# A change to a kernel

A Trainium2 kernel in Tile. Each change is traced through the code before it is run; then its result is given, and at the end why.

## The inputs

From the reference program:

~~~python
D_MODEL = 1024
BATCH = 1
SEQ = 128
DEPTH = 4
DEC_BATCH = 1
DEC_SEQ = 256
PAST_LEN = 128
GRID_W = 64
N_MIXERS = 3
N_MLA = (DEPTH + 2) // 3
N_HGRN = (DEPTH + 1) // 3
N_SWA = DEPTH // 3
MLA_HEADS = 8
MLA_Q_LORA = 512
MLA_KV_LORA = 256
MLA_NOPE_DIM = 128
MLA_ROPE_DIM = 64
MLA_V_DIM = 128
MLA_SCALE = (MLA_NOPE_DIM + MLA_ROPE_DIM) ** -0.5
HG_HEADS = 8
HG_DK = D_MODEL // HG_HEADS
HG_DV = D_MODEL // HG_HEADS
HG_CHUNK = 32
SWA_HEADS = 16
SWA_KV_HEADS = 4
SWA_GROUP = SWA_HEADS // SWA_KV_HEADS
SWA_HEAD_DIM = 64
SWA_WINDOW = 128
SWA_BLOCK = 128
SWA_SCALE = SWA_HEAD_DIM ** -0.5
D_FF = -(-8 * D_MODEL // (3 * 256)) * 256
Q_BLOCK = 128
ROPE_BASE = 10000.0
NORM_EPS = 1e-6
NEG_INF = -1e30
kernel_name = 'hybrid_dit_mla_hgrn2_swa_step'
F32 = jnp.float32
~~~

The reference program's inputs, by name, type and shape:

~~~text
x_prompt: float32 [1, 128, 1024]
x_sample: float32 [1, 256, 1024]
cache_mla_ckv: float32 [1, 2, 128, 256]
cache_mla_krope: float32 [1, 2, 128, 64]
state_hgrn: float32 [1, 1, 2, 8, 128, 128]
cache_swa_k: float32 [1, 1, 128, 4, 64]
cache_swa_v: float32 [1, 1, 128, 4, 64]
c: float32 [1, 1024]
c_ctx: float32 [1024]
ada_w: float32 [4, 1024, 6144]
ada_b: float32 [4, 6144]
norm_mix: float32 [4, 1024]
norm_ffn: float32 [4, 1024]
ffn_w_gate: float32 [4, 1024, 2816]
ffn_w_up: float32 [4, 1024, 2816]
ffn_w_down: float32 [4, 2816, 1024]
final_norm: float32 [1024]
mla_w_dq: float32 [2, 1024, 512]
mla_q_norm: float32 [2, 512]
mla_w_uq: float32 [2, 512, 1536]
mla_w_dkv: float32 [2, 1024, 320]
mla_kv_norm: float32 [2, 256]
mla_w_uk: float32 [2, 256, 1024]
mla_w_uv: float32 [2, 256, 1024]
mla_w_o: float32 [2, 1024, 1024]
hg_w_q: float32 [1, 1024, 1024]
hg_w_f: float32 [1, 2, 1024, 1024]
hg_w_i: float32 [1, 1024, 1024]
hg_w_g: float32 [1, 1024, 1024]
hg_o_norm: float32 [1, 128]
hg_w_o: float32 [1, 1024, 1024]
hg_lb_logits: float32 [2, 4, 1024]
swa_w_q: float32 [1, 1024, 1024]
swa_w_k: float32 [1, 1024, 256]
swa_w_v: float32 [1, 1024, 256]
swa_w_o: float32 [1, 1024, 1024]
swa_sink: float32 [1, 16]
~~~

## The kernel

This version passes the check below. Parts that the changes do not touch are left out, as marked.

~~~python
from contextlib import ExitStack, contextmanager
import ml_dtypes
import numpy as np
import concourse.bacc as _bacc
import concourse.bass as bass
import concourse.tile as tile
from concourse import mybir
from concourse.bass_utils import run_bass_kernel_spmd
F32 = mybir.dt.float32
F32R = mybir.dt.float32r
BF16 = mybir.dt.bfloat16
I32 = mybir.dt.int32
AF = mybir.ActivationFunctionType
ALU = mybir.AluOpType
AX = mybir.AxisListType
PSUM = bass.MemoryType.PSUM
P = 128
D = 1024
KD = 8
T = 384
TB = 386
NC = 128
DEPTH = 4
NFF = 22
EPS = 1e-6
GRID_W = 64
MLA_SCALE = 192 ** -0.5
SWA_SCALE = 64 ** -0.5
GROUPS = ((0, 0, NC), (1, NC, T))
SWAP16 = list(range(16, 32)) + list(range(16))
FEED = 0.5
WB = 3
RB = 5
LAG = 1
C_GAIN = 0
C_QN = 72
C_KVN = 80
C_ON = 84
C_SINK = 85
C_LB = 101
C_ADAB = 165
C_CC = 357
C_N = 373
def build(nc, tc, ia, oa, layers=range(DEPTH)):
    with ExitStack() as top:
        _build(nc, tc, ia, oa, layers, top)
def _build(nc, tc, ia, oa, layers, top):
    V, S, G, TE, SP = nc.vector, nc.scalar, nc.gpsimd, nc.tensor, nc.sync
    const = top.enter_context(tc.tile_pool(name="const", bufs=1))
    wp = top.enter_context(tc.tile_pool(name="wp", bufs=1))
    hp = top.enter_context(tc.tile_pool(name="hp", bufs=1))
    tp = top.enter_context(tc.tile_pool(name="tp", bufs=2))
    pacc = top.enter_context(tc.tile_pool(name="pacc", bufs=2, space=PSUM))
    patt = top.enter_context(tc.tile_pool(name="patt", bufs=3, space=PSUM))
    pmis = top.enter_context(tc.tile_pool(name="pmis", bufs=1, space=PSUM))
    def acc():
        return pacc.tile([P, 512], F32, tag="acc", name="acc")
    def scp():
        return patt.tile([P, 512], F32, tag="sc", name="scps")
    def ttp():
        return patt.tile([P, 512], F32, tag="tt", name="ttps", bufs=2)
    def misp():
        return pmis.tile([P, 512], F32, tag="mis", name="misps")
    rot = [0]
    def acc6():
        rot[0] += 1
        return (acc, scp)[rot[0] % 2]()
    cst = const.tile([P, C_N], F32, name="cst")
    SP.dma_start(out=cst, in_=ia["cst"])
    xT = const.tile([P, KD, T], F32, name="xT")
    ident = const.tile([P, 128], F32, name="ident")
    gains = cst[:, C_GAIN:C_QN].rearrange("p (a k) -> p a k", k=8)
    epst = const.tile([P, 1], F32, name="epst")
    V.memset(epst, EPS)
    ones = {}
    for n in (1024, 512, 256, 128):
        ones[n] = const.tile([P, P], F32, name=f"ones{n}")
        G.memset(ones[n], 1.0 / n)
    cond = const.tile([P, 8, 32], F32, name="cond")
    V.memset(cond, 0.0)
    last_silu = [S.activation(out=cond[:, :, 0:2], in_=cst[:, C_CC:C_CC + 16].rearrange("p (k v) -> p k v", v=2),
                              func=AF.Silu)]
    cbc = const.tile([P, 2, 1024], F32, name="cbc")
    def ln_exp():
        with tc.issue_after(last_silu[0].ins):
            S.preload_act_table_set("natural_log_exp_and_others")
    feed = []
    extra = []
    started = []
    credit = [0.0, 0.0]
    def wsplit(src, cols):
        raw = wp.tile([P, 1024], F32, tag="raw", name="raw", bufs=RB)
        d = SP.dma_start(out=raw[:, :cols], in_=src)
        hi = wp.tile([P, 1024], F32R, tag="whi", name="whi", bufs=WB)
        lo = wp.tile([P, 1024], F32R, tag="wlo", name="wlo", bufs=WB)
        a = S.activation(out=hi[:, :cols], in_=raw[:, :cols], func=AF.Copy)
        b = V.tensor_tensor(out=lo[:, :cols], in0=raw[:, :cols], in1=hi[:, :cols].bitcast(F32), op=ALU.subtract)
        credit[0] += credit[1]
        start = credit[0] >= 1.0 and feed
        if start:
            credit[0] -= 1.0
        ada_tick(bool(start), d.ins, a.ins, b.ins)
        return hi, lo
    def mm3(out, ah, al, bh, bl, start, stop):
        TE.matmul(out, lhsT=ah, rhs=bh, start=start, stop=False)
        TE.matmul(out, lhsT=ah, rhs=bl, start=False, stop=False)
        TE.matmul(out, lhsT=al, rhs=bh, start=False, stop=stop)
    def gemm(ps, w, n, xh, xl, k0=0, off=0, start=True, stop=True):
        hi, lo = w
        for k in range(n):
            c = slice(off + k * 128, off + (k + 1) * 128)
            mm3(ps, hi[:, c], lo[:, c], xh[:, k0 + k], xl[:, k0 + k],
                start and k == 0, stop and k == n - 1)
    def rstd_of(sumsq, n, r):
        ps = misp()[:, :T]
        for i, q in enumerate(sumsq):
            TE.matmul(ps, lhsT=ones[n], rhs=q, start=i == 0, stop=i == len(sumsq) - 1)
        y = tp.tile([P, T], F32, tag="rsy", name="rsy", bufs=1)
        t = tp.tile([P, T], F32, tag="rst", name="rst", bufs=1)
        S.activation(out=r, in_=ps, func=AF.Ln, bias=epst)
        S.activation(out=y, in_=r, func=AF.Exp, scale=-0.5)
        V.tensor_tensor(out=t, in0=y, in1=y, op=ALU.mult)
        V.scalar_tensor_tensor(out=t, in0=ps, scalar=EPS, in1=t, op0=ALU.add, op1=ALU.mult)
        V.tensor_scalar(out=t, in0=t, scalar1=-0.5, scalar2=1.5, op0=ALU.mult, op1=ALU.add)
        V.tensor_tensor(out=r, in0=y, in1=t, op=ALU.mult)
        return r
    class SumSq:
        def __init__(self, tag, count, split=False):
            self.t = tp.tile([P, T], F32, tag="ss" + tag, name="ss" + tag, bufs=1)
            self.n = 0
            self.count = count
            self.split = split
            self.parts = [self.t]
        def add(self, src, bias=None):
            q = self.t if self.n == 0 else tp.tile([P, T], F32, tag="sq", name="sq")
            if bias is None:
                S.activation(out=q, in_=src, func=AF.Square)
            else:
                for v, c0, c1 in GROUPS:
                    S.activation(out=q[:, c0:c1], in_=src[:, c0:c1], func=AF.Square, bias=bias[:, v:v + 1])
            self.n += 1
            if self.n == self.count and self.split:
                self.parts.append(q)
            elif self.n > 1:
                V.tensor_tensor(out=self.t, in0=self.t, in1=q, op=ALU.add)
    mods = {}
    def mod_of(L):
        if L not in mods:
            mods[L] = const.tile([P, 6, 8, 2], F32, tag="mod", name="mod", bufs=2)
        return mods[L]
    def ada_pe(L, g, tag, bufs):
        mod = mod_of(L)
        ps = ttp()
        for k in range(8):
            if g == 0 and k in (2, 4):
                SP.dma_start(out=xT[:, 2 * k - 4:2 * k], in_=ia["xT"][:, 2 * k - 4:2 * k])
            for hf in range(2):
                raw = wp.tile([P, 1024], F32, tag=tag, name="araw", bufs=bufs)
                c0 = g * 2048 + hf * 1024
                SP.dma_start(out=raw, in_=ia["ada0"][k * 128:(k + 1) * 128, c0:c0 + 1024])
                for c2 in range(2):
                    ct = hf * 2 + c2
                    TE.matmul(ps[32 * ct:32 * ct + 32, :], lhsT=cond[:, k, :],
                              rhs=raw[:, c2 * 512:(c2 + 1) * 512], start=k == 0, stop=k == 7,
                              tile_position=(0, 32 * ct))
        sb = wp.tile([P, 1024], F32, tag=tag, name="adasb", bufs=bufs)[:, 0:512]
        S.activation(out=sb, in_=ps, func=AF.Copy)
        pt = misp()
        for j in range(4):
            TE.transpose(pt[:, j * 128:(j + 1) * 128], sb[:, j * 128:(j + 1) * 128], ident)
        src = pt.rearrange("p (j c v) -> p c j v", j=4, v=32)[:, :, :, 0:2]
        dst = mod[:, 2 * g:2 * g + 2].rearrange("p s (c j) v -> p (s c) j v", j=4)
        b0 = C_ADAB + L * 48 + g * 16
        bias = cst[:, b0:b0 + 16].rearrange("p (c j) -> p c j", j=4).unsqueeze(3).to_broadcast([P, 4, 4, 2])
        V.tensor_tensor(out=dst, in0=src, in1=bias, op=ALU.add)
    prods, sums = [], []
    def ada_tick(start, d, a, b):
        while sums and sums[0][0] <= 0:
            _, L, seg = sums.pop(0)
            b0 = C_ADAB + L * 48 + seg * 8
            mod = mods[L]
            with tc.issue_after(b):
                V.tensor_tensor(out=mod[:, seg], in0=mod[:, seg],
                                in1=cst[:, b0:b0 + 8].unsqueeze(2).to_broadcast([P, 8, 2]), op=ALU.add)
        while prods and prods[0][0] <= 0:
            _, L, seg, k, pr = prods.pop(0)
            with tc.issue_after(a):
                for v in range(2):
                    S.activation(out=pr[v], in_=pr[v], func=AF.Copy, accum_out=mod_of(L)[:, seg, k, v:v + 1])
            if k == 7:
                sums.append([1, L, seg])
        for q in prods + sums:
            q[0] -= 1
        if start:
            L, seg, k = feed.pop(0)
            raw = wp.tile([P, 1024], F32, tag="araw", name="araw", bufs=2)
            with tc.issue_after(d):
                SP.dma_start(out=raw, in_=ia["adaT"][L, seg * 8 + k])
            pr = wp.tile([P, 1024], F32, tag="apr", name="apr", bufs=1)
            G.tensor_tensor(out=pr, in0=raw, in1=cbc[:, 0], op=ALU.mult)
            G.tensor_tensor(out=raw, in0=raw, in1=cbc[:, 1], op=ALU.mult)
            prods.append([LAG, L, seg, k, (pr, raw)])
    def ada_jobs(L, segs):
        feed.extend((L, seg, k) for seg in segs for k in range(8))
    def need(L, *segs):
        left = ([q for q in feed if q[0] == L and q[1] in segs]
                + [q for q in prods if q[1] == L and q[2] in segs]
                + [q for q in sums if q[1] == L and q[2] in segs])
        assert not left, left
    class Norm:
        def __init__(self, L, which):
            need(L, 3 * which, 3 * which + 1)
            mod = mods[L]
            self.A = tp.tile([P, 8, 2], F32, tag="modA", name="modA")
            gi = L if which == 0 else 4 + L
            V.scalar_tensor_tensor(out=self.A, in0=mod[:, 3 * which + 1], scalar=1.0,
                                   in1=gains[:, gi].unsqueeze(2).to_broadcast([P, 8, 2]),
                                   op0=ALU.add, op1=ALU.mult)
            self.hh = hp.tile([P, KD, TB], F32R, tag="hh", name="hh")
            self.hl = hp.tile([P, KD, TB], F32R, tag="hl", name="hl")
            B = mod[:, 3 * which]
            S.activation(out=self.hh[:, :, T:TB], in_=B, func=AF.Copy)
            V.tensor_tensor(out=self.hl[:, :, T:TB], in0=B, in1=self.hh[:, :, T:TB].bitcast(F32), op=ALU.subtract)
            self.ss = SumSq("x", KD)
        def chunk(self, k):
            self.ss.add(xT[:, k])
            for v, c0, c1 in GROUPS:
                a = self.A[:, k, v:v + 1]
                S.activation(out=self.hh[:, k, c0:c1], in_=xT[:, k, c0:c1], func=AF.Copy, scale=a)
                V.scalar_tensor_tensor(out=self.hl[:, k, c0:c1], in0=xT[:, k, c0:c1], scalar=a,
                                       in1=self.hh[:, k, c0:c1].bitcast(F32), op0=ALU.mult, op1=ALU.subtract)
        def done(self):
            self.r = rstd_of(self.ss.parts, 1024, tp.tile([P, T], F32, tag="rh", name="rh", bufs=1))
        def proj(self, src, pool):
            w = early.pop(0) if early else wsplit(src, 1024)
            ps = pool()
            gemm(ps[:, :TB], w, 8, self.hh, self.hl)
            b = tp.tile([P, 2], F32, tag="hb", name="hb", bufs=8)
            V.tensor_copy(out=b, in_=ps[:, T:TB])
            t = tp.tile([P, T], F32, tag="ev", name="ev", bufs=3)
            V.tensor_tensor(out=t, in0=ps[:, :T], in1=self.r, op=ALU.mult)
            return t, b
    class Final:
        def __init__(self):
            self.ss = SumSq("x", KD, True)
        def chunk(self, k):
            self.ss.add(xT[:, k])
            S.activation(out=xT[:, k], in_=xT[:, k], func=AF.Copy, scale=gains[:, 8, k:k + 1])
        def done(self):
            self.r = rstd_of(self.ss.parts, 1024, tp.tile([P, T], F32, tag="rh", name="rh", bufs=1))
    def residual(L, which, m, ps, nxt):
        for v, c0, c1 in GROUPS:
            V.scalar_tensor_tensor(out=xT[:, m, c0:c1], in0=ps[:, c0:c1],
                                   scalar=mods[L][:, 3 * which + 2, m, v:v + 1],
                                   in1=xT[:, m, c0:c1], op0=ALU.mult, op1=ALU.add)
        nxt.chunk(m)
    def proj_out(L, src, oh, ol):
        while extra:
            extra.pop(0)()
        need(L, 2)
        nxt = Norm(L, 1)
        for m in range(8):
            w = wsplit(src[m], 1024)
            ps = acc()
            gemm(ps[:, :T], w, 8, oh, ol)
            residual(L, 0, m, ps, nxt)
        nxt.done()
        return nxt
    def addb(eng, out, t, b, rows=slice(0, P), cols=(0, T)):
        for v, c0, c1 in GROUPS:
            c0, c1 = max(c0, cols[0]), min(c1, cols[1])
            if c0 >= c1:
                continue
            o = out[:, c0 - cols[0]:c1 - cols[0]]
            if eng is S:
                S.activation(out=o, in_=t[rows, c0:c1], func=AF.Identity, bias=b[rows, v:v + 1])
            else:
                eng.tensor_scalar(out=o, in0=t[rows, c0:c1], scalar1=b[rows, v:v + 1], scalar2=None, op0=ALU.add)
    def ohl():
        return (hp.tile([P, KD, T], F32R, tag="bh", name="oh"), hp.tile([P, KD, T], F32R, tag="bl", name="ol"))
    def to_tokens(dst, t, pool):
        ps = pool()
        for i in range(3):
            TE.transpose(ps[:, i * 128:(i + 1) * 128], t[:, i * 128:(i + 1) * 128], ident)
        S.activation(out=dst, in_=ps[:, :T].rearrange("p (t c) -> p t c", t=3), func=AF.Copy)
    def load_tab(pool):
        tab = pool.tile([P, 2, 256], F32, name="tab")
        SP.dma_start(out=tab, in_=ia["tab"][:, 0:512].rearrange("p (a t) -> p a t", a=2))
        return tab
    def rope(tab, dst, z, tmp_pool):
        sh = tmp_pool.tile([P, 256], F32, tag="rsh", name="rsh", bufs=1)
        V.stream_shuffle(out=sh, in_=z, mask=SWAP16)
        t1 = tmp_pool.tile([P, 256], F32, tag="rt1", name="rt1", bufs=1)
        G.tensor_tensor(out=t1, in0=z, in1=tab[:, 0], op=ALU.mult)
        V.tensor_tensor(out=sh, in0=sh, in1=tab[:, 1], op=ALU.mult)
        for d, rows in dst:
            V.tensor_tensor(out=d, in0=t1[rows], in1=sh[rows], op=ALU.add)
    def softmax_pt(pool, psA, psB, scale, sink, ptb):
        m3 = pool.tile([P, 3], F32, tag="m3", name="m3")
        V.tensor_reduce(out=m3[:, 0:1], in_=psA[:, 0:128], axis=AX.X, op=ALU.max)
        V.tensor_reduce(out=m3[:, 1:2], in_=psA[:, 128:512], axis=AX.X, op=ALU.max)
        V.tensor_reduce(out=m3[:, 2:3], in_=psB[:, 0:384], axis=AX.X, op=ALU.max)
        nm = pool.tile([P, 3], F32, tag="nm", name="nm")
# ... lines 304 to 307 left out
        pr = pool.tile([P, 896], F32, tag="pr", name="pr")
        s3 = pool.tile([P, 3], F32, tag="s3", name="s3")
        for i, (src, c0, c1) in enumerate(((psA[:, 0:128], 0, 128), (psA[:, 128:512], 128, 512),
                                           (psB[:, 0:384], 512, 896))):
            S.activation(out=pr[:, c0:c1], in_=src, func=AF.Exp, scale=scale, bias=nm[:, i:i + 1],
                         accum_out=s3[:, i:i + 1])
        if sink is not None:
            es = pool.tile([P, 3], F32, tag="es", name="es")
            S.activation(out=es, in_=nm, func=AF.Exp, bias=sink[0])
            V.tensor_tensor(out=s3, in0=s3, in1=es, op=ALU.add)
        r3 = pool.tile([P, 3], F32, tag="r3", name="r3")
        V.reciprocal(out=r3, in_=s3)
        for i, (c0, c1) in enumerate(((0, 128), (128, 512), (512, 896))):
            V.tensor_scalar(out=pr[:, c0:c1], in0=pr[:, c0:c1], scalar1=r3[:, i:i + 1], scalar2=None,
                            op0=ALU.mult)
        pt = pool.tile([P, 896], F32, tag="pt", name="pt", bufs=ptb)
# ... lines 324 to 327 left out
        S.activation(out=pt[:, 0:512], in_=t1, func=AF.Copy)
# ... lines 329 to 331 left out
        V.tensor_copy(out=pt[:, 512:896], in_=t2[:, 0:384])
        return pt
    def pv(out, v, c0, c1, pt, **kw):
        TE.matmul(out[:, 0:128], lhsT=v[:, 0, c0:c1], rhs=pt[:, 0:128], start=True, stop=True, **kw)
        for j in range(3):
            TE.matmul(out[:, 128:384], lhsT=v[:, 1 + j, c0:c1], rhs=pt[:, 128 + 256 * j:384 + 256 * j],
                      start=j == 0, stop=j == 2, **kw)
    def mla(L, j, H):
        with ExitStack() as es:
            p1 = es.enter_context(tc.tile_pool(name="mla1", bufs=1))
            p2 = es.enter_context(tc.tile_pool(name="mla2", bufs=2))
            tab = load_tab(p1)
            ckv = p1.tile([P, 2, 512], F32, name="ckv")
            SP.dma_start(out=ckv[:, :, 384:512], in_=ia["cckv"][j])
            kr = [p1.tile([P, 512], F32, name=f"kr{e}") for e in range(2)]
# ... lines 347 to 357 left out
            rk = rstd_of(kss.parts, 256, p1.tile([P, T], F32, tag="rq", name="rk"))
            ch = p1.tile([P, 2, 512], F32R, name="ch")
            cl = p1.tile([P, 2, 512], F32R, name="cl")
# ... lines 361 to 369 left out
            z = p2.tile([P, 256], F32, tag="z", name="z")
# ... lines 371 to 374 left out
            qh = p1.tile([P, 4, T], F32R, name="qh")
            ql = p1.tile([P, 4, T], F32R, name="ql")
# ... lines 377 to 385 left out
            rq = rstd_of(qss.parts, 512, p1.tile([P, T], F32, tag="rq", name="rq"))
            oh, ol = ohl()
            vh = [hp.tile([P, 4, 512], F32, tag=n, name="v") for n in ("hh", "hl")]
            uqw = {}
            for hpair in range(4):
# ... lines 391 to 406 left out
                for b in range(3):
# ... lines 408 to 412 left out
                    qt = p2.tile([P, T], F32, tag="qn", name="qn", bufs=5)
                    if b < 2:
                        V.tensor_tensor(out=qt, in0=ps[:, :T], in1=rq, op=ALU.mult)
                    else:
                        V.tensor_tensor(out=qt[:, :NC], in0=ps[:, :NC], in1=rq[:, :NC], op=ALU.mult)
                        z = p2.tile([P, 256], F32, tag="z", name="z")
# ... lines 419 to 421 left out
                for e in range(2):
# ... lines 423 to 426 left out
                    kn = p2.tile([P, 512], F32, tag="kn", name="kn")
# ... lines 428 to 440 left out
    def swa(L, H):
        with ExitStack() as es:
            p1 = es.enter_context(tc.tile_pool(name="swa1", bufs=1))
            p2 = es.enter_context(tc.tile_pool(name="swa2", bufs=2))
            tab = load_tab(p1)
            bm = p1.tile([P, 384], BF16, name="bm")
            SP.dma_start(out=bm, in_=ia["bm"])
            nsink = p1.tile([P, 16], F32, name="nsink")
            V.tensor_scalar(out=nsink, in0=cst[:, C_SINK:C_SINK + 16], scalar1=-1.0, scalar2=None, op0=ALU.mult)
            kz = [[p1.tile([P, 512], F32, name=f"kz{b}{e}") for e in range(2)] for b in range(2)]
            v = p1.tile([P, 4, 256], F32, name="sv")
            SP.dma_start(out=v[:, 3], in_=ia["cv"])
            for b in range(2):
# ... lines 454 to 459 left out
                z = p2.tile([P, 256], F32, tag="z", name="z")
# ... lines 461 to 471 left out
            for blk in range(8):
                b = blk // 4
                t, hb = H.proj(ia["sq"][blk], acc)
                qt = p2.tile([P, T], F32, tag="qt", name="qt")
                addb(S, qt, t, hb, cols=(0, NC))
                z = p2.tile([P, 256], F32, tag="z", name="z")
# ... lines 478 to 498 left out
    def lower_bounds(p1):
        lg = cst[:, C_LB:C_LB + 64].rearrange("p (d a h) -> p d a h", d=2, a=4)
        mx = p1.tile([P, 2, 8], F32, name="lbmx")
        V.tensor_tensor(out=mx, in0=lg[:, :, 0], in1=lg[:, :, 1], op=ALU.max)
        for a in (2, 3):
            V.tensor_tensor(out=mx, in0=mx, in1=lg[:, :, a], op=ALU.max)
        e = p1.tile([P, 2, 4, 8], F32, name="lbe")
        V.tensor_tensor(out=e, in0=lg, in1=mx.unsqueeze(2).to_broadcast([P, 2, 4, 8]), op=ALU.subtract)
        S.activation(out=e, in_=e, func=AF.Exp)
        sm = p1.tile([P, 2, 8], F32, name="lbs")
        V.tensor_tensor(out=sm, in0=e[:, :, 0], in1=e[:, :, 1], op=ALU.add)
        for a in (2, 3):
            V.tensor_tensor(out=sm, in0=sm, in1=e[:, :, a], op=ALU.add)
        V.reciprocal(out=sm, in_=sm)
        p0 = p1.tile([P, 2, 8], F32, name="lbp0")
        V.tensor_tensor(out=p0, in0=e[:, :, 0], in1=sm, op=ALU.mult)
        lb = p1.tile([P, 2, 8], F32, name="lb")
        V.tensor_tensor(out=lb, in0=e[:, :, 1], in1=sm, op=ALU.mult)
        V.tensor_tensor(out=lb, in0=lb, in1=p0, op=ALU.add)
        V.tensor_tensor(out=lb, in0=lb, in1=p0, op=ALU.subtract)
        om = p1.tile([P, 2, 8], F32, name="lbom")
        V.tensor_scalar(out=om, in0=lb, scalar1=-1.0, scalar2=1.0, op0=ALU.mult, op1=ALU.add)
        return lb, om
    def rsqrt_small(pool, x):
        n = x.shape[-1]
        V.tensor_scalar(out=x, in0=x, scalar1=1.0 / P, scalar2=EPS, op0=ALU.mult, op1=ALU.add)
        t = pool.tile([P, n], I32, tag="rqt", name="rqt")
        V.tensor_scalar(out=t, in0=x.bitcast(I32), scalar1=1, scalar2=None, op0=ALU.logical_shift_right)
        y = pool.tile([P, n], F32, tag="rqy", name="rqy")
        V.tensor_scalar(out=y.bitcast(I32), in0=t, scalar1=-1, scalar2=0x5f3759df, op0=ALU.mult, op1=ALU.add)
        q = pool.tile([P, n], F32, tag="rqq", name="rqq")
        for _ in range(3):
            V.tensor_tensor(out=q, in0=y, in1=y, op=ALU.mult)
            V.scalar_tensor_tensor(out=q, in0=q, scalar=-0.5, in1=x, op0=ALU.mult, op1=ALU.mult)
            V.scalar_tensor_tensor(out=y, in0=q, scalar=1.5, in1=y, op0=ALU.add, op1=ALU.mult)
        return y
    def hgrn(L, H):
        with ExitStack() as es:
            p1 = es.enter_context(tc.tile_pool(name="hg1", bufs=1))
            p2 = es.enter_context(tc.tile_pool(name="hg2", bufs=2))
            lm = p1.tile([P, 7, 128], mybir.dt.uint8, name="lm")
            lw = wp.tile([P, 1024], I32, tag="araw", name="lw", bufs=2)
            SP.dma_start(out=lw[:, 0:896], in_=ia["lm"].rearrange("p a s -> p (a s)"))
            V.tensor_copy(out=lm.rearrange("p a s -> p (a s)"), in_=lw[:, 0:896])
            one = p1.tile([P, 1], F32, name="one")
            V.memset(one, 1.0)
            lb, om = lower_bounds(p1)
            oh, ol = ohl()
            for hpair in range(4):
                q = p1.tile([P, 2, T], F32, tag="q", name="q")
                g = p1.tile([P, 2, T], F32, tag="g", name="g")
                K2 = p2.tile([P, 2, 2, T], F32, tag="K2", name="K2")
                f2 = p1.tile([P, 2, 2, T], F32, tag="f2", name="f2")
                Q2 = p1.tile([P, 2, 2, T], F32, tag="Q2", name="Q2")
                v = p1.tile([P, 3, 256], F32, tag="v", name="hv")
                def head_proj(i, e):
                    h = 2 * hpair + e
                    t, hb = H.proj(ia["hw"][i, h], acc)
                    if i == 4:
                        addb(V, t, t, hb)
                        to_tokens(v[:, :, e * 128:(e + 1) * 128], t, acc)
                        return
                    sg = p2.tile([P, T], F32, tag="sg", name="sg", bufs=1)
                    for vv, c0, c1 in GROUPS:
# ... lines 563 to 577 left out
                st = p1.tile([P, 2, 2, 128], F32, tag="st", name="st")
                for d in range(2):
                    SP.dma_start(out=st[:, d], in_=ia["st"][d, 2 * hpair:2 * hpair + 2].rearrange("h k v -> k h v"))
                att = p1.tile([P, 2, 3, 128], F32, tag="attm", name="attm")
                K = [K2[:, d].rearrange("p e t -> p (e t)") for d in range(2)]
                Q = [Q2[:, 1 - d].rearrange("p e t -> p (e t)") for d in range(2)]
# ... lines 584 to 598 left out
                Lt = p2.tile([P, 2, T], F32, tag="Lt", name="Lt")
# ... lines 600 to 604 left out
                for i in range(7):
                    hs = 1 << i
                    n = 768 // (2 * hs)
                    def half(t, x):
                        return t.rearrange("p (n two h) -> p n two h", two=2, h=hs)[:, :, x]
                    Lt = p2.tile([P, 2, T], F32, tag="Lt", name="Lt")
# ... lines 611 to 613 left out
                    def rhs(e, t):
                        base = Q2[:, 0, e, t * 128:(t + 1) * 128]
                        return bass.AP(tensor=base.tensor, offset=base.offset,
                                       ap=[list(base.ap[0]), [2 * hs, 64 // hs], [768 + hs, 2], [1, hs]])
                    level(Lt, rhs, i)
                    Fh = Fprev.rearrange("p d (n two) -> p d n two", two=2)
                    Fn = p1.tile([P, 2, n], F32, tag=f"F{i}", name="F")
                    def edge(d, x):
                        return Fh[:, d, :, x].unsqueeze(2).to_broadcast([P, n, hs])
# ... lines 623 to 628 left out
                s1 = p1.tile([P, 2, 2, 128], F32, tag="s1", name="s1")
                for e in range(2):
# ... lines 631 to 636 left out
                    kt = p2.tile([P, 512], F32, tag="kt", name="kt", bufs=1)
# ... lines 638 to 644 left out
                    so = p1.tile([P, 2, 128], F32, tag="so", name="so")
# ... lines 646 to 652 left out
                m6 = p2.tile([P, 6], F32, tag="m6", name="m6")
                pos = []
                for e in range(2):
# ... lines 656 to 665 left out
                    sq = tp.tile([P, T], F32, tag="sq", name="sq")
# ... lines 667 to 672 left out
                for e in range(2):
                    h = 2 * hpair + e
                    o = p2.tile([P, T], F32, tag="o", name="o", bufs=1)
                    for t in range(3):
                        tt = slice(t * 128, (t + 1) * 128)
                        S.activation(out=o[:, tt], in_=pos[e][:, tt], func=AF.Copy, scale=r6[:, 3 * e + t:3 * e + t + 1])
                    ps = ttp()
                    for t in range(3):
                        tt = slice(t * 128, (t + 1) * 128)
                        TE.transpose(ps[:, tt], o[:, tt], ident)
                    o2 = p2.tile([P, T], F32, tag="o2", name="o2", bufs=1)
                    V.scalar_tensor_tensor(out=o2, in0=ps[:, :T], scalar=cst[:, C_ON:C_ON + 1], in1=g[:, e],
                                           op0=ALU.mult, op1=ALU.mult)
                    S.activation(out=oh[:, h], in_=o2, func=AF.Copy)
                    V.tensor_tensor(out=ol[:, h], in0=o2, in1=oh[:, h].bitcast(F32), op=ALU.subtract)
            ln_exp()
            return proj_out(L, ia["ho"], oh, ol)
    def ffn(L, H, make_next):
        with ExitStack() as es:
            p1 = es.enter_context(tc.tile_pool(name="ff1", bufs=1))
            p2 = es.enter_context(tc.tile_pool(name="ff2", bufs=2))
            if feed and not started:
                started.append(1)
                SP.dma_start(out=cbc, in_=ia["cbc"])
                last_silu[0] = S.activation(out=cbc, in_=cbc, func=AF.Silu)
                credit[1] = FEED
            bh, bl = ohl()
            ah = p1.tile([P, NFF - KD, T], F32R, name="ah")
            al = p1.tile([P, NFF - KD, T], F32R, name="al")
            for f in range(NFF):
                tg, bg = H.proj(ia["gu"][L, f, 0], acc)
                tu, bu = H.proj(ia["gu"][L, f, 1], scp)
                s = p2.tile([P, T], F32, tag="s", name="s")
                for v, c0, c1 in GROUPS:
                    last_silu[0] = S.activation(out=s[:, c0:c1], in_=tg[:, c0:c1], func=AF.Silu, bias=bg[:, v:v + 1])
                for v, c0, c1 in GROUPS:
                    V.scalar_tensor_tensor(out=s[:, c0:c1], in0=tu[:, c0:c1], scalar=bu[:, v:v + 1],
                                           in1=s[:, c0:c1], op0=ALU.add, op1=ALU.mult)
                dh, dl = (bh[:, f], bl[:, f]) if f < KD else (ah[:, f - KD], al[:, f - KD])
                S.activation(out=dh, in_=s, func=AF.Copy)
                V.tensor_tensor(out=dl, in0=s, in1=dh.bitcast(F32), op=ALU.subtract)
            ln_exp()
            need(L, 5)
            nxt = make_next()
            for m in range(8):
                ps = acc6()
                for k0, n in ((0, 8), (8, 8), (16, 6)):
                    w = wsplit(ia["dn"][L, m, :, k0 * 128:(k0 + n) * 128], n * 128)
                    xh, xl, kk = (bh, bl, 0) if k0 == 0 else (ah, al, k0 - KD)
                    gemm(ps[:, :T], w, n, xh, xl, k0=kk, start=k0 == 0, stop=k0 == 16)
                residual(L, 1, m, ps, nxt)
            nxt.done()
            return nxt
    layers = list(layers)
    early = []
    SP.dma_start(out=ident, in_=ia["tab"][:, 512:640])
    ada_pe(layers[0], 0, "raw", RB)
    ln_exp()
    if layers[0] == 0:
        early.extend(wsplit(ia["dkv"][0, b], 1024) for b in range(2))
    extra.append(lambda: ada_pe(layers[0], 1, "araw", 2))
    extra.append(lambda: ada_pe(layers[0], 2, "araw", 2))
    for L in layers[1:]:
        ada_jobs(L, (1, 0, 2, 4, 3, 5))
    H = Norm(layers[0], 0)
    for k in range(KD):
        H.chunk(k)
    H.done()
    for n, L in enumerate(layers):
        if L % 3 == 0:
            H = mla(L, L // 3, H)
        elif L % 3 == 1:
            H = hgrn(L, H)
        else:
            H = swa(L, H)
        H = ffn(L, H, (lambda: Norm(layers[n + 1], 0)) if n + 1 < len(layers) else Final)
    for k0, k1 in ((0, 2), (2, 4), (4, 6), (6, 7), (7, 8)):
        (G if k0 == 6 else V).tensor_tensor(out=xT[:, k0:k1], in0=xT[:, k0:k1],
                                            in1=H.r.unsqueeze(1).to_broadcast([P, k1 - k0, T]), op=ALU.mult)
        (S if k0 in (2, 6) else SP).dma_start(out=oa["o_y"][:, k0:k1], in_=xT[:, k0:k1])
def _blk(w):
    k, m = w.shape
    return np.ascontiguousarray(w.reshape(k // 128, 128, m // 128, 128).transpose(2, 1, 0, 3)
                                .reshape(m // 128, 128, k))
def _mov(w, n):
    k, m = w.shape
    kc = 1024 // n
    a = w.reshape(k // (128 * kc), kc, 128, m // n, n).transpose(3, 0, 2, 1, 4)
    return np.ascontiguousarray(a.reshape(m // n, k // (128 * kc), 128, 1024))
def _fm(a):
    return np.moveaxis(a.reshape(a.shape[:-1] + (a.shape[-1] // 128, 128)), -1, 0).reshape(128, -1)
SWA_ORDER = [4 * (2 * b + e) + r for b in range(2) for r in range(4) for e in range(2)]
def _tables():
    inv = (np.float32(10000.0) ** (-np.arange(16, dtype=np.float32) / np.float32(16))).astype(np.float32)
    t = np.arange(256)
    pos = np.stack([t // GRID_W, t % GRID_W]).astype(np.float32)
    ang = (pos[:, None, :] * inv[None, :, None]).astype(np.float32).astype(np.float64)
    cos, sin = np.cos(ang), np.sin(ang)
    c64 = np.concatenate([np.concatenate([cos[a], cos[a]]) for a in range(2)])
    s64 = np.concatenate([np.concatenate([-sin[a], sin[a]]) for a in range(2)])
    tab = np.concatenate([np.tile(c64, (2, 1)), np.tile(s64, (2, 1)), np.eye(128)], axis=1).astype(np.float32)
    i = np.arange(128)
    neg = -1e30
    bm = np.concatenate([np.eye(128), np.where(i[None, :] > i[:, None], neg, 0.0),
                         np.where(i[None, :] < i[:, None], neg, 0.0)], axis=1).astype(ml_dtypes.bfloat16)
    x = i[:, None] ^ i[None, :]
    lm = np.stack([(x >> b) == 1 for b in range(7)], axis=1).astype(np.int32)
    return tab, bm, lm
def layout(a, L0=0):
    a = {k: np.asarray(v) for k, v in a.items()}
    tab, bm, lm = _tables()
    x = np.concatenate([a["x_prompt"][0], a["x_sample"][0]], axis=0)
    sink = a["swa_sink"][0][SWA_ORDER]
    cst = np.concatenate([
        _fm(np.concatenate([a["norm_mix"], a["norm_ffn"], a["final_norm"][None]])),
        _fm(a["mla_q_norm"]), _fm(a["mla_kv_norm"]), _fm(a["hg_o_norm"]),
        np.broadcast_to(sink[None], (128, 16)), _fm(a["hg_lb_logits"]), _fm(a["ada_b"]),
        np.stack([a["c_ctx"], a["c"][0]], axis=0).reshape(2, 8, 128).transpose(2, 1, 0).reshape(128, 16),
    ], axis=1)
    d = {"cst": np.ascontiguousarray(cst), "tab": tab, "bm": bm, "lm": lm}
    d["xT"] = np.ascontiguousarray(x.T.reshape(8, 128, T).transpose(1, 0, 2))
    d["ada0"] = np.ascontiguousarray(a["ada_w"][L0])
    d["adaT"] = np.ascontiguousarray(a["ada_w"].transpose(0, 2, 1)).reshape(DEPTH, 48, 128, 1024)
    cc = np.concatenate([a["c_ctx"], a["c"][0]])
    d["cbc"] = np.ascontiguousarray(np.broadcast_to(cc[None], (128, 2048)).reshape(128, 2, 1024))
    d["gu"] = np.stack([np.stack([_blk(a["ffn_w_gate"][L]), _blk(a["ffn_w_up"][L])], axis=1) for L in range(DEPTH)])
    d["dn"] = np.stack([_blk(a["ffn_w_down"][L]) for L in range(DEPTH)])
    dkv, dq, uq, uk, uv, mo = [], [], [], [], [], []
# ... lines 801 to 824 left out
OUTS = {"o_y": (128, 8, T), "o_ckv": (2, 128, 2, 128), "o_krope": (2, 64, 128), "o_st": (2, 8, 128, 128),
        "o_sk": (2, 128, 128), "o_sv": (128, 256)}
def unlayout(r):
    y = np.ascontiguousarray(r["o_y"].transpose(2, 1, 0).reshape(T, D))
    ckv = r["o_ckv"].transpose(0, 3, 2, 1).reshape(1, 2, 128, 256)
    krope = r["o_krope"].transpose(0, 2, 1).reshape(1, 2, 128, 64)
    st = r["o_st"].reshape(1, 1, 2, 8, 128, 128)
    sk = r["o_sk"].transpose(2, 0, 1).reshape(1, 1, 128, 4, 64)
    sv = r["o_sv"].reshape(1, 1, 128, 4, 64)
    return tuple(np.ascontiguousarray(z) for z in (y[None, :NC], y[None, NC:], ckv, krope, st, sk, sv))
def kernel(**inputs):
    ins = layout(inputs)
    nc = _bacc.Bacc("TRN2", target_bir_lowering=False, num_devices=1)
    ia = {k: nc.dram_tensor(k, v.shape, mybir.dt.from_np(v.dtype), kind="ExternalInput").ap()
          for k, v in ins.items()}
    oa = {k: nc.dram_tensor(k, s, F32, kind="ExternalOutput").ap() for k, s in OUTS.items()}
    with tile.TileContext(nc) as tc:
        build(nc, tc, ia, oa)
    nc.finalize()
    r = run_bass_kernel_spmd(nc, [ins], core_ids=[0])
    return unlayout({k: r.results[0][k] for k in OUTS})
~~~

## The check

Each version is built for the chip and then run in the instruction-level simulator with its race detector on. The run must end, and the outputs must be finite and agree with the reference within bounds. A version can fail by a data race, a semaphore race, a deadlock, NaN or inf, wrong values, a read of memory that it has not written, or a refusal by the build. The simulator fills memory that was never written with NaN and refuses most reads of bytes that still belong to an earlier tile. Tile gives a tile its slot at its first write; tiles of one tag take their slots in the order in which the code first writes them, while other ready work may be reordered; a deadlock over slots is found when the kernel is built.

## Change 1, to the kernel above

~~~diff
--- before.py
+++ after.py
@@ -1,4 +1,4 @@
-from contextlib import ExitStack, contextmanager
+from contextlib import ExitStack, nullcontext
 import ml_dtypes
 import numpy as np
 import concourse.bacc as _bacc
@@ -30,8 +30,9 @@
 SWAP16 = list(range(16, 32)) + list(range(16))
 FEED = 0.5
 WB = 3
-RB = 5
-LAG = 1
+RB = 4
+AB = 3
+LAG = 2
 C_GAIN = 0
 C_QN = 72
 C_KVN = 80
@@ -68,7 +69,8 @@
     cst = const.tile([P, C_N], F32, name="cst")
     SP.dma_start(out=cst, in_=ia["cst"])
     xT = const.tile([P, KD, T], F32, name="xT")
-    ident = const.tile([P, 128], F32, name="ident")
+    idsel = const.tile([P, 134], F32, name="idsel")
+    ident, sel4, sel2 = idsel[:, 0:128], idsel[:, 128:132], idsel[:, 132:134]
     gains = cst[:, C_GAIN:C_QN].rearrange("p (a k) -> p a k", k=8)
     epst = const.tile([P, 1], F32, name="epst")
     V.memset(epst, EPS)
@@ -86,21 +88,18 @@
             S.preload_act_table_set("natural_log_exp_and_others")
     feed = []
     extra = []
+    early = []
     started = []
     credit = [0.0, 0.0]
-    def wsplit(src, cols):
+    def wsplit(src, cols, keep=False):
         raw = wp.tile([P, 1024], F32, tag="raw", name="raw", bufs=RB)
         d = SP.dma_start(out=raw[:, :cols], in_=src)
         hi = wp.tile([P, 1024], F32R, tag="whi", name="whi", bufs=WB)
         lo = wp.tile([P, 1024], F32R, tag="wlo", name="wlo", bufs=WB)
         a = S.activation(out=hi[:, :cols], in_=raw[:, :cols], func=AF.Copy)
         b = V.tensor_tensor(out=lo[:, :cols], in0=raw[:, :cols], in1=hi[:, :cols].bitcast(F32), op=ALU.subtract)
-        credit[0] += credit[1]
-        start = credit[0] >= 1.0 and feed
-        if start:
-            credit[0] -= 1.0
-        ada_tick(bool(start), d.ins, a.ins, b.ins)
-        return hi, lo
+        ada_tick(d.ins, a.ins, b.ins)
+        return (hi, lo, raw) if keep else (hi, lo)
     def mm3(out, ah, al, bh, bl, start, stop):
         TE.matmul(out, lhsT=ah, rhs=bh, start=start, stop=False)
         TE.matmul(out, lhsT=ah, rhs=bl, start=False, stop=False)
@@ -148,68 +147,78 @@
         if L not in mods:
             mods[L] = const.tile([P, 6, 8, 2], F32, tag="mod", name="mod", bufs=2)
         return mods[L]
-    def ada_pe(L, g, tag, bufs):
+    def ada_pe(L, seg, tag, bufs, x_at=()):
         mod = mod_of(L)
         ps = ttp()
         for k in range(8):
-            if g == 0 and k in (2, 4):
-                SP.dma_start(out=xT[:, 2 * k - 4:2 * k], in_=ia["xT"][:, 2 * k - 4:2 * k])
-            for hf in range(2):
-                raw = wp.tile([P, 1024], F32, tag=tag, name="araw", bufs=bufs)
-                c0 = g * 2048 + hf * 1024
-                SP.dma_start(out=raw, in_=ia["ada0"][k * 128:(k + 1) * 128, c0:c0 + 1024])
-                for c2 in range(2):
-                    ct = hf * 2 + c2
-                    TE.matmul(ps[32 * ct:32 * ct + 32, :], lhsT=cond[:, k, :],
-                              rhs=raw[:, c2 * 512:(c2 + 1) * 512], start=k == 0, stop=k == 7,
-                              tile_position=(0, 32 * ct))
+            if k in x_at:
+                c = 4 * x_at.index(k)
+                SP.dma_start(out=xT[:, c:c + 4], in_=ia["xT"][:, c:c + 4])
+            raw = wp.tile([P, 1024], F32, tag=tag, name="araw", bufs=bufs)
+            SP.dma_start(out=raw, in_=ia["ada0"][k * 128:(k + 1) * 128, seg * 1024:(seg + 1) * 1024])
+            for ct in range(2):
+                q = 2 * (k % 2) + ct
+                TE.matmul(ps[32 * q:32 * q + 32, :], lhsT=cond[:, k, :], rhs=raw[:, ct * 512:(ct + 1) * 512],
+                          start=k < 2, stop=k >= 6, tile_position=(0, 32 * q))
         sb = wp.tile([P, 1024], F32, tag=tag, name="adasb", bufs=bufs)[:, 0:512]
         S.activation(out=sb, in_=ps, func=AF.Copy)
         pt = misp()
         for j in range(4):
-            TE.transpose(pt[:, j * 128:(j + 1) * 128], sb[:, j * 128:(j + 1) * 128], ident)
-        src = pt.rearrange("p (j c v) -> p c j v", j=4, v=32)[:, :, :, 0:2]
-        dst = mod[:, 2 * g:2 * g + 2].rearrange("p s (c j) v -> p (s c) j v", j=4)
-        b0 = C_ADAB + L * 48 + g * 16
-        bias = cst[:, b0:b0 + 16].rearrange("p (c j) -> p c j", j=4).unsqueeze(3).to_broadcast([P, 4, 4, 2])
-        V.tensor_tensor(out=dst, in0=src, in1=bias, op=ALU.add)
+            TE.matmul(pt[:, j * 4:(j + 1) * 4], lhsT=sb[:, j * 128:(j + 1) * 128], rhs=sel4, start=True, stop=True)
+        src = pt[:, 0:16].rearrange("p (j c v) -> p c j v", j=4, v=2)
+        b0 = C_ADAB + L * 48 + seg * 8
+        bias = cst[:, b0:b0 + 8].rearrange("p (c j) -> p c j", j=4).unsqueeze(3).to_broadcast([P, 2, 4, 2])
+        V.tensor_tensor(out=mod[:, seg].rearrange("p (c j) v -> p c j v", j=4), in0=src, in1=bias, op=ALU.add)
     prods, sums = [], []
-    def ada_tick(start, d, a, b):
+    def ada_start(d):
+        L, seg, k = feed.pop(0)
+        raw = wp.tile([P, 1024], F32, tag="araw", name="araw", bufs=AB)
+        with tc.issue_after(d) if d else nullcontext():
+            SP.dma_start(out=raw, in_=ia["adaT"][L, seg * 8 + k])
+        pr = wp.tile([P, 1024], F32, tag="apr", name="apr", bufs=1)
+        G.tensor_tensor(out=pr, in0=raw, in1=cbc[:, 0], op=ALU.mult)
+        G.tensor_tensor(out=raw, in0=raw, in1=cbc[:, 1], op=ALU.mult)
+        prods.append([LAG, L, seg, k, (pr, raw)])
+    def ada_sum(a):
+        _, L, seg, k, pr = prods.pop(0)
+        with tc.issue_after(a) if a else nullcontext():
+            for v in range(2):
+                S.activation(out=pr[v], in_=pr[v], func=AF.Copy, accum_out=mod_of(L)[:, seg, k, v:v + 1])
+        if k == 7:
+            sums.append([1, L, seg])
+    def ada_bias(b):
+        _, L, seg = sums.pop(0)
+        b0 = C_ADAB + L * 48 + seg * 8
+        mod = mods[L]
+        with tc.issue_after(b) if b else nullcontext():
+            V.tensor_tensor(out=mod[:, seg], in0=mod[:, seg],
+                            in1=cst[:, b0:b0 + 8].unsqueeze(2).to_broadcast([P, 8, 2]), op=ALU.add)
+    def ada_tick(d, a, b):
         while sums and sums[0][0] <= 0:
-            _, L, seg = sums.pop(0)
-            b0 = C_ADAB + L * 48 + seg * 8
-            mod = mods[L]
-            with tc.issue_after(b):
-                V.tensor_tensor(out=mod[:, seg], in0=mod[:, seg],
-                                in1=cst[:, b0:b0 + 8].unsqueeze(2).to_broadcast([P, 8, 2]), op=ALU.add)
+            ada_bias(b)
         while prods and prods[0][0] <= 0:
-            _, L, seg, k, pr = prods.pop(0)
-            with tc.issue_after(a):
-                for v in range(2):
-                    S.activation(out=pr[v], in_=pr[v], func=AF.Copy, accum_out=mod_of(L)[:, seg, k, v:v + 1])
-            if k == 7:
-                sums.append([1, L, seg])
+            ada_sum(a)
         for q in prods + sums:
             q[0] -= 1
-        if start:
-            L, seg, k = feed.pop(0)
-            raw = wp.tile([P, 1024], F32, tag="araw", name="araw", bufs=2)
-            with tc.issue_after(d):
-                SP.dma_start(out=raw, in_=ia["adaT"][L, seg * 8 + k])
-            pr = wp.tile([P, 1024], F32, tag="apr", name="apr", bufs=1)
-            G.tensor_tensor(out=pr, in0=raw, in1=cbc[:, 0], op=ALU.mult)
-            G.tensor_tensor(out=raw, in0=raw, in1=cbc[:, 1], op=ALU.mult)
-            prods.append([LAG, L, seg, k, (pr, raw)])
+        credit[0] += credit[1]
+        while credit[0] >= 1.0 and feed:
+            credit[0] -= 1.0
+            ada_start(d)
     def ada_jobs(L, segs):
         feed.extend((L, seg, k) for seg in segs for k in range(8))
     def need(L, *segs):
-        left = ([q for q in feed if q[0] == L and q[1] in segs]
-                + [q for q in prods if q[1] == L and q[2] in segs]
-                + [q for q in sums if q[1] == L and q[2] in segs])
-        assert not left, left
+        def late(q, o):
+            return any(x[o] == L and x[o + 1] in segs for x in q)
+        while late(feed, 0):
+            ada_start(None)
+        while late(prods, 1):
+            ada_sum(None)
+        while late(sums, 1):
+            ada_bias(None)
     class Norm:
         def __init__(self, L, which):
-            need(L, 3 * which, 3 * which + 1)
+            need(L, 3 * which + 1)
+            self.L, self.which = L, which
             mod = mods[L]
             self.A = tp.tile([P, 8, 2], F32, tag="modA", name="modA")
             gi = L if which == 0 else 4 + L
@@ -218,10 +227,12 @@
                                    op0=ALU.add, op1=ALU.mult)
             self.hh = hp.tile([P, KD, TB], F32R, tag="hh", name="hh")
             self.hl = hp.tile([P, KD, TB], F32R, tag="hl", name="hl")
-            B = mod[:, 3 * which]
+            self.ss = SumSq("x", KD)
+        def shift(self):
+            need(self.L, 3 * self.which)
+            B = mods[self.L][:, 3 * self.which]
             S.activation(out=self.hh[:, :, T:TB], in_=B, func=AF.Copy)
             V.tensor_tensor(out=self.hl[:, :, T:TB], in0=B, in1=self.hh[:, :, T:TB].bitcast(F32), op=ALU.subtract)
-            self.ss = SumSq("x", KD)
         def chunk(self, k):
             self.ss.add(xT[:, k])
             for v, c0, c1 in GROUPS:
@@ -232,17 +243,23 @@
         def done(self):
             self.r = rstd_of(self.ss.parts, 1024, tp.tile([P, T], F32, tag="rh", name="rh", bufs=1))
         def proj(self, src, pool):
-            w = early.pop(0) if early else wsplit(src, 1024)
+            if early:
+                return early.pop(0)
+            w = wsplit(src, 1024)
             ps = pool()
             gemm(ps[:, :TB], w, 8, self.hh, self.hl)
             b = tp.tile([P, 2], F32, tag="hb", name="hb", bufs=8)
             V.tensor_copy(out=b, in_=ps[:, T:TB])
+            return self.scaled(ps), b
+        def scaled(self, ps):
             t = tp.tile([P, T], F32, tag="ev", name="ev", bufs=3)
             V.tensor_tensor(out=t, in0=ps[:, :T], in1=self.r, op=ALU.mult)
-            return t, b
+            return t
     class Final:
         def __init__(self):
             self.ss = SumSq("x", KD, True)
+        def shift(self):
+            pass
         def chunk(self, k):
             self.ss.add(xT[:, k])
             S.activation(out=xT[:, k], in_=xT[:, k], func=AF.Copy, scale=gains[:, 8, k:k + 1])
@@ -259,6 +276,7 @@
             extra.pop(0)()
         need(L, 2)
         nxt = Norm(L, 1)
+        nxt.shift()
         for m in range(8):
             w = wsplit(src[m], 1024)
             ps = acc()
@@ -537,7 +555,7 @@
             p1 = es.enter_context(tc.tile_pool(name="hg1", bufs=1))
             p2 = es.enter_context(tc.tile_pool(name="hg2", bufs=2))
             lm = p1.tile([P, 7, 128], mybir.dt.uint8, name="lm")
-            lw = wp.tile([P, 1024], I32, tag="araw", name="lw", bufs=2)
+            lw = wp.tile([P, 1024], I32, tag="araw", name="lw", bufs=AB)
             SP.dma_start(out=lw[:, 0:896], in_=ia["lm"].rearrange("p a s -> p (a s)"))
             V.tensor_copy(out=lm.rearrange("p a s -> p (a s)"), in_=lw[:, 0:896])
             one = p1.tile([P, 1], F32, name="one")
@@ -691,7 +709,7 @@
         with ExitStack() as es:
             p1 = es.enter_context(tc.tile_pool(name="ff1", bufs=1))
             p2 = es.enter_context(tc.tile_pool(name="ff2", bufs=2))
-            if feed and not started:
+            if not started:
                 started.append(1)
                 SP.dma_start(out=cbc, in_=ia["cbc"])
                 last_silu[0] = S.activation(out=cbc, in_=cbc, func=AF.Silu)
@@ -714,6 +732,7 @@
             ln_exp()
             need(L, 5)
             nxt = make_next()
+            nxt.shift()
             for m in range(8):
                 ps = acc6()
                 for k0, n in ((0, 8), (8, 8), (16, 6)):
@@ -725,19 +744,46 @@
             return nxt
     layers = list(layers)
     early = []
-    SP.dma_start(out=ident, in_=ia["tab"][:, 512:640])
-    ada_pe(layers[0], 0, "raw", RB)
+    SP.dma_start(out=idsel, in_=ia["tab"][:, 512:646])
+    ada_pe(layers[0], 1, "raw", RB, (2, 4))
     ln_exp()
-    if layers[0] == 0:
-        early.extend(wsplit(ia["dkv"][0, b], 1024) for b in range(2))
-    extra.append(lambda: ada_pe(layers[0], 1, "araw", 2))
-    extra.append(lambda: ada_pe(layers[0], 2, "araw", 2))
+    for seg in (2, 4, 3, 5):
+        extra.append(lambda seg=seg: ada_pe(layers[0], seg, "araw", AB))
     for L in layers[1:]:
         ada_jobs(L, (1, 0, 2, 4, 3, 5))
     H = Norm(layers[0], 0)
+    lead = 3 if layers[0] == 0 else 0
+    firsts = [wsplit(ia["dkv"][0, b], 1024, True) for b in range(lead)]
     for k in range(KD):
         H.chunk(k)
+    heads = []
+    for hi, lo, _ in firsts:
+        ps = acc6()
+        gemm(ps[:, :T], (hi, lo), 8, H.hh, H.hl)
+        heads.append(ps)
     H.done()
+    heads = [H.scaled(ps) for ps in heads]
+    ada_pe(layers[0], 0, "araw", AB)
+    H.shift()
+    if lead:
+        bp = tp.tile([P, T], F32, tag="sq", name="bp")[:, 0:256].rearrange("p (k c) -> p k c", c=32)
+        V.memset(bp, 0.0)
+        V.tensor_copy(out=bp[:, :, 0:2], in_=mods[0][:, 0])
+        ps = ttp()
+        for b in range(lead):
+            for k in range(8):
+                q = k % 4
+                TE.matmul(ps[32 * q:32 * q + 32, b * 128:(b + 1) * 128], lhsT=bp[:, k, :],
+                          rhs=firsts[b][2][:, k * 128:(k + 1) * 128], start=k < 4, stop=k >= 4,
+                          tile_position=(0, 32 * q))
+        sb = tp.tile([P, T], F32, tag="sq", name="bsb")
+        S.activation(out=sb, in_=ps[:, 0:T], func=AF.Copy)
+        pt = misp()
+        for b in range(lead):
+            TE.matmul(pt[:, 2 * b:2 * b + 2], lhsT=sb[:, b * 128:(b + 1) * 128], rhs=sel2, start=True, stop=True)
+            hb = tp.tile([P, 2], F32, tag="hb", name="hb", bufs=8)
+            V.tensor_copy(out=hb, in_=pt[:, 2 * b:2 * b + 2])
+            early.append((heads[b], hb))
     for n, L in enumerate(layers):
         if L % 3 == 0:
             H = mla(L, L // 3, H)
@@ -770,8 +816,11 @@
     cos, sin = np.cos(ang), np.sin(ang)
     c64 = np.concatenate([np.concatenate([cos[a], cos[a]]) for a in range(2)])
     s64 = np.concatenate([np.concatenate([-sin[a], sin[a]]) for a in range(2)])
-    tab = np.concatenate([np.tile(c64, (2, 1)), np.tile(s64, (2, 1)), np.eye(128)], axis=1).astype(np.float32)
     i = np.arange(128)
+    sel4 = (i[:, None] % 64) == np.array([0, 1, 32, 33])[None]
+    sel2 = (i[:, None] % 32) == np.arange(2)[None]
+    tab = np.concatenate([np.tile(c64, (2, 1)), np.tile(s64, (2, 1)), np.eye(128), sel4, sel2],
+                         axis=1).astype(np.float32)
     neg = -1e30
     bm = np.concatenate([np.eye(128), np.where(i[None, :] > i[:, None], neg, 0.0),
                          np.where(i[None, :] < i[:, None], neg, 0.0)], axis=1).astype(ml_dtypes.bfloat16)
~~~

### Trace

1. The diff, in order.
   - Constants: RB 5→4, new AB=3, LAG 1→2.
   - `ident` becomes a slice of `idsel` [P,134], with `sel4` and `sel2` beside it.
   - `early` is declared sooner, `wsplit` gains `keep`, and credit moves into `ada_tick`.
   - `ada_pe` handles one segment, with two k parities spread over four column tiles and `sel4` matmuls.
   - `ada_tick` splits into `ada_start`, `ada_sum` and `ada_bias`, and `need` drains instead of asserting.
   - `Norm.shift` is separated from `__init__`; `proj` returns finished pairs from `early`; `scaled` is new.
   - `proj_out` and `ffn` call `shift`; `lw` uses AB; the `feed` test is dropped in `ffn`.
   - The prologue runs three first gemms before `shift`, then a bias product through `bp` and `sel2`.
   - `_tables` appends `sel4` and `sel2`.

2. Tables. `tab` is now 256+256+128+4+2 = 646 columns, and the DMA takes 512:646 = 134, the width of `idsel`. `i` is defined before its first use. `load_tab` still reads 0:512. Widths agree.

3. `ada_pe`. For k=0, q is 0,1; for k=1, q is 2,3; k=6 and 7 repeat these with stop. Each q is one quadrant, started once (k<2), and the Trainium skill's PSUM page limits a first matmul's clearing to the bank and the quadrants written. A row i = 32q+v has i%64 = 32·ct+v, so `sel4` column 2·ct+v adds both parities. Output column 4j+2ct+v maps through "p (j c v) -> p c j v" to channel chunk 4·ct+j, as `mod[:, seg]` expects. The xT loads at k=2 and 4 cover 0:4 and 4:8. The algebra holds. The `pt` matmuls are single start/stop groups on disjoint columns, so clearing each other's bits loses nothing.

4. Feeding with LAG=2. A job started at tick t has its counter decremented in t+1 and t+2, and its sum is traced at t+3. With 0.5 credit per tick the next start is at t+2. Does `apr`, with bufs=1, then lock? Job 2's first write to `pr` waits for job 1's sum, which is traced one tick later. That sum depends on job 1's products and on `a` of tick t+3. That `a` needs its own `raw` and a `whi` slot, freed by matmuls; none of these needs job 2's `pr`. Other ready work may be reordered, so no cycle is visible. `araw` holds two jobs plus `lw` at most, within three slots. `cbc` is written at the top of the first `ffn`, before any start, since credit[1] is zero until then and layer 0 has no feed entries.

5. `need` drains. By `Norm(1,0)` there have been 44 splits and hence 22 starts, so segments 1 and 0 (16 jobs) have started. Even if a drain runs, it starts, sums and adds the bias in list order. `mod` has two slots; layer 2's first sum comes only after 48 layer-1 starts, which is past layer 0's last `residual` in `ffn` (34 starts). That closes by the counts.

6. Space. `raw` loses 4096 bytes per partition, `araw` gains 4096, and `idsel` adds 24 before padding. Growth is small, and the total cannot be formed because parts of mla are left out.

7. Prologue slots. `firsts` holds three whi, three wlo (WB=3) and three raw of four. `acc6` gives sc, acc, sc. Three `ev` tiles fill bufs=3. The banks total 2+3+2+1 = 8. How mla consumes the three `early` pairs is left out and is not guessed at.

8. The first gemms. `H.hh` and `H.hl` are allocated as
   `hp.tile([P, KD, TB], F32R, ...)`, with TB = 386. The new call is
   `gemm(ps[:, :T], (hi, lo), 8, H.hh, H.hl)`.
   Inside `gemm`, the moving operand is `xh[:, k0 + k]`, with no column slice. So for b=0, k=0: out is [128,384], lhsT is `hi[:, 0:128]` = [128,128], rhs is `H.hh[:, 0]` = [128,386]. Does anything cut rhs to T? `mm3` passes `bh` straight to `TE.matmul`; `gemm` is unchanged; `hh` is not re-sliced at the call. The other printed T-wide calls pass `oh/ol` or `bh/bl/ah/al`, all allocated with T columns, and `proj` pairs `ps[:, :TB]` with the TB-wide operands. Only this new call mixes 384 and 386. A middle trip (b=1, k=4) and the last (b=2, k=7) have the same mismatch, in all three matmuls of `mm3`.

9. The consequence. A matmul produces one output column per moving column (the Trainium skill's TensorE page: one column of rhs enters per cycle, N columns out). With 386 in and 384 out, the instruction's operands disagree. A check on matmul shapes would stop this at trace time, before any simulation.

10. The same operand has a second fault. Columns T:TB of `hh` and `hl` are written only in `shift()`, called after `H.done()` and `ada_pe(layers[0], 0, ...)`. `chunk` writes only c0:c1 of GROUPS, ending at 384. So the 386-wide read covers two columns per k that nothing has written. If the shape were let through, this would be a read of unwritten memory.

11. Remaining prologue. `bp` is 256 columns as (8,32), zeroed and then filled from `mods[0][:, 0]`, which `ada_pe` for segment 0 has written. For each b, each q is started once at k<4 and finished at k+4. The b groups share a quadrant's bank in turn, each complete before the next starts. `sel2` sums the four quadrants. Each `hb` is [P,2]. This part is consistent.

12. Weighing. The 386-against-384 operand is certain on every schedule and is met while the kernel is traced, ahead of the unwritten columns, which need a run. The `apr` order is only a remote risk. The forecast is a refusal by the build at the first prologue gemm, with a read of unwritten columns as the alternative if the build does not compare the widths.

Verdict before the run: the build refuses it (chance of passing: 5 in 100).

### Result

The version was refused by the build.

~~~text
AssertionError: matmul output free dimension mismatch: expected 386 (rhs free dimension), but got 384
  line 47, in build: _build(nc, tc, ia, oa, layers, top)
  line 762, in _build: gemm(ps[:, :T], (hi, lo), 8, H.hh, H.hl)
  line 111, in gemm: mm3(ps, hi[:, c], lo[:, c], xh[:, k0 + k], xl[:, k0 + k],
  line 104, in mm3: TE.matmul(out, lhsT=ah, rhs=bh, start=start, stop=False)
~~~

## Trying a fix

Step 8 found this fault: "expected 386 (rhs free dimension)" is TB, the width of `H.hh[:, 0]`, and "got 384" is T, the width of `ps[:, :T]`. The change's new prologue `gemm` call must pass both moving operands cut to T, which also removes step 10's unwritten columns.

~~~diff
--- before.py
+++ after.py
@@ -760,5 +760,5 @@
     for hi, lo, _ in firsts:
         ps = acc6()
-        gemm(ps[:, :T], (hi, lo), 8, H.hh, H.hl)
+        gemm(ps[:, :T], (hi, lo), 8, H.hh[:, :, :T], H.hl[:, :, :T])
         heads.append(ps)
     H.done()
~~~

All three matmuls of `mm3` now pair 384 moving columns with 384 output columns, and they read only what `chunk` wrote. The bias columns come from `bp`, as intended. The patch adds no tile. What remains are faults that the refusal hid: the small growth of `idsel` against an unknown SBUF total, the `apr` slot whose next write is now traced before the previous sum, and the left-out mla lines that consume `early`. None shows a cycle, so passing is likelier. Chance of passing: 77 in 100.

The patched version passed the check.

The pass confirms that cutting both operands to T suffices for this check; the patched version was not run on a chip. The patch cures the fault and adds no order. It gives up nothing of the change: the gemms still precede `shift()`, and the bias still comes from `bp`. The other printed T-wide calls take operands with T columns, so no second place needs mending.

## Why change 1 failed

The rule that decides, that output and rhs free dimensions agree, comes from the message. Before the change, the printed products of `H.hh` ran through `proj`, whose `gemm(ps[:, :TB], w, 8, self.hh, self.hl)` gave both sides the same width, after `__init__` had written the shift columns. The refusal came while the code was traced, so no order of execution could avoid it.

On a chip. The build refuses this version, so no program exists and nothing reaches a chip.

The trace in hindsight. The forecast was right. Step 8 decided it, by carrying the width from the allocation through `gemm` to the matmul; steps 2 and 4 hold on a recount: 134 table columns, and a sum traced at t+3 while the next start falls at t+2.

Step 9 left open whether the build compares the widths; the message settles that it does. Step 10's second fault, the unwritten columns T:TB, was never reached by a run, and the patched version lacks it through the same slice. Its pass also settles for the check the `apr` order of step 4, the slots of step 7 and the space of step 6. How mla takes the `early` pairs stays unprinted, but the pass covers it too.

To carry over. When a new call reuses a tile that is wider than the result it feeds, because its extra columns are filled later, compare the rhs width with the output width through each helper, and check that all columns read are already written.
